# A change to a kernel

A Trainium2 kernel in Tile. Each change is traced through the code before it is run; then its result is given, and at the end why.

## The inputs

From the reference program:

~~~python
D_MODEL = 1024
BATCH = 1
SEQ = 256
DEPTH = 2
HEAD_DIM = 64
ROPE_THETA = 10000.0
EPS = 1e-6
Q_BLOCK = 128
A_HEADS = 4
MOBA_BLOCK = 256
MOBA_TOPK = 3
B_HEADS = 8
B_KV_HEADS = 2
WINDOW = 128
C_HEADS = 4
C_HALF = HEAD_DIM // 2
N_BRANCH = 3
D_FF = 2816
CONV_W = 3
A_W = A_HEADS * HEAD_DIM
B_QW = B_HEADS * HEAD_DIM
B_KVW = B_KV_HEADS * HEAD_DIM
C_W = C_HEADS * HEAD_DIM
IN_SIZES = (A_W, A_W, A_W, B_QW, B_KVW, B_KVW, C_W, C_W, C_W, N_BRANCH * D_MODEL)
IN_COLS = sum(IN_SIZES)
SPLIT_POINTS = tuple(np.cumsum(IN_SIZES)[:-1].tolist())
RWKV_HEADS = 8
RWKV_HEAD_DIM = 64
RWKV_WIDTH = RWKV_HEADS * RWKV_HEAD_DIM
DECAY_LORA = 64
AAA_LORA = 64
GATE_LORA = 128
RWKV_GN_EPS = 64e-5
RWKV_COLS = 3 * RWKV_WIDTH + DECAY_LORA + AAA_LORA + GATE_LORA
CONF_WIDTH = 256
CONF_CONV_WIDTH = 31
CONF_COLS = 2 * CONF_WIDTH
SHORT_WIDTH = 256
SHORT_CONV_WIDTH = 3
SHORT_COLS = 3 * SHORT_WIDTH
N_BRANCHES = 3
GATE_COLS = N_BRANCHES * D_MODEL
N_EXPERTS = 8
TOP_K = 2
def setup_inputs(seed=0):
    out = dict(first_inputs(seed))
    for name, value in second_inputs(seed + 1).items():
        if name != "x":
            out[name + "_2"] = value
    return out
def setup_inputs(seed=0):
    import zlib
    import numpy as np
    out = dict(_drawn_inputs(seed))
    spreads = {}
    factors = {'qn_a': 7.883,
     'kn_a': 8.0,
     'qn_b': 8.0,
     'kn_b': 8.0,
     'sinks': 7.046,
     'qn_c': 3.396,
     'kn_c': 3.256,
     'subln': 3.274,
     'conv_b': 4.725,
     'rwkv_w2_2': 8.0,
     'rwkv_a0_2': 5.546,
     'rwkv_k_k_2': 43.535,
     'rwkv_k_a_2': 7.489,
     'rwkv_ln_g_2': 30.483,
     'rwkv_ln_b_2': 29.517,
     'conf_dw_b_2': 5.206,
     'conf_ln_g_2': 21.696,
     'conf_ln_b_2': 23.408}
    for name, (base, spread) in spreads.items():
        noise = np.random.default_rng([zlib.crc32(name.encode()), seed]).standard_normal(out[name].shape)
        drawn = base * np.exp(spread * noise) if base else spread * noise
        out[name] = __import__('jax').numpy.asarray(drawn.astype(out[name].dtype))
    for name, factor in factors.items():
        out[name] = (out[name] * factor).astype(out[name].dtype)
    return out
~~~

## The kernel

This version passes the check below. Parts that the changes do not touch are left out, as marked.

~~~python
import math
from collections import deque
from contextlib import ExitStack
from itertools import islice
import numpy as np
import concourse.bass as bass
import concourse.tile as tile
from concourse import mybir
from concourse._compat import with_exitstack
F32 = mybir.dt.float32
F32R = mybir.dt.float32r
I32 = mybir.dt.int32
AF = mybir.ActivationFunctionType
ALU = mybir.AluOpType
AX = mybir.AxisListType
PSUM = bass.MemoryType.PSUM
T = 256
D = 1024
FF = 2816
NEG = -1.0e30
RAW_BUFS = 3
RAW_MOE = 7
G2_BUFS = 12
AT_RESULTS = 1
GA = 2
GS = 2
S2_BUFS = 9
B4_BUFS = 7
NORM_AT = 9
NTAP = 1
LAG_M = 2
LAG_T = 1
G_S0 = 1
G_S1 = 1
G_S2 = 1
G_S3 = 1
G_S4 = 1
G_F1 = 0
G_F2 = 1
G_F3 = 0
G_F4 = 1
G_LAST = 1
LAG_F = 2
RATE = 1.05
START_B = 20
M2_BUFS = 11
HL_BUFS = 8
ALPHA = (2.0 * 2) ** 0.25
DECAY_C = math.exp(-0.5)
# ... lines 50 to 65 left out
CST = {}
# ... lines 67 to 72 left out
CST_N = _o
def constants():
    c = np.zeros((128, CST_N), np.float32)
    def put(n, a):
        lo, hi = CST[n]
        c[:, lo:hi] = a
# ... lines 79 to 119 left out
def units(w, kt, cols):
    k, n = w.shape[-2:]
    lead = w.shape[:-2]
    a = w.reshape(lead + (k // (128 * kt), kt, 128, n // cols, cols))
    nl = len(lead)
    a = a.transpose(tuple(range(nl)) + (nl + 3, nl, nl + 2, nl + 1, nl + 4))
    return np.ascontiguousarray(a).reshape(lead + (-1, 128, kt * cols))
def funits(w):
    u = units(w, 8, 256)
    a = u.reshape(u.shape[:-1] + (8, 2, 128))
    return np.ascontiguousarray(a.swapaxes(-3, -2)).reshape(u.shape)
def colvec(v):
    return np.ascontiguousarray(v.reshape(-1, 128).T)
QB_PERM = [0, 4, 1, 5, 2, 6, 3, 7]
def prep(inp):
# ... lines 135 to 150 left out
    o["w1"] = np.concatenate(u + [g.reshape(2, 12, 128, 2048), wp, wo, wu, wd], 1)
    bc = [a[n][:, QB_PERM] if n == "sinks" else a[n] for n in BC1]
    o["bc1"] = np.concatenate(bc, 1)
    cw = a["conv_w"].reshape(2, 3, 2, 22, 128).transpose(0, 4, 1, 3, 2).reshape(2, 128, 132)
# ... lines 155 to 195 left out
class Kern:
    def __init__(self, ctx, tc, aps):
        self.tc, self.nc, self.a = tc, tc.nc, aps
        nc = self.nc
        E = ctx.enter_context
        self.cp = E(tc.tile_pool(name="cp", bufs=1))
        self.dp = E(tc.tile_pool(name="dp", bufs=1, space=bass.MemoryType.DRAM))
        self.wp = E(tc.tile_pool(name="wp", bufs=1))
        self.mp = E(tc.tile_pool(name="mp", bufs=1))
        self.ps = E(tc.tile_pool(name="ps", bufs=1, space=PSUM))
        self.ident = self.cp.tile([128, 128], F32, name="ident")
        self.cst = self.cp.tile([128, CST_N - 128], F32, name="cst")
        self.fences, self.tail, self.loaded = [], None, False
    def c(self, n):
        return self.ident if n == "ident" else self.cs(CST[n][0], CST[n][1])
    def cs(self, lo, hi):
        return self.cst[:, lo - 128:hi - 128]
    def acc(self, shape, nm="acc"):
        return self.ps.tile(shape, F32, name="acc", bufs=4)
    def mmt(self, shape):
        return self.ps.tile(shape, F32, name="mm", bufs=2)
    def trt(self, shape):
        return self.ps.tile(shape, F32, name="tr", bufs=2)
    def unit(self, src, halves=(0, 1)):
        nc = self.nc
        raw = self.wp.tile([128, 2048], F32, name="wraw", bufs=RAW_BUFS)
        sl = slice(1024 * halves[0], 1024 * halves[-1] + 1024)
        nc.sync.dma_start(raw[:, sl], src[:, sl])
        hl = {}
        fence = self.fences.pop(0) if self.fences else None
        with ExitStack() as ctx:
            self.after(ctx, fence)
            for n in halves:
                h = self.wp.tile([128, 1024], F32R, name="hl", bufs=HL_BUFS)
                l = self.wp.tile([128, 1024], F32R, name="hl", bufs=HL_BUFS)
                self.split(h, l, raw[:, 1024 * n:1024 * n + 1024])
                hl[n] = (h, l)
        def get(c0, n):
            h, l = hl[c0 // 1024]
            c0 %= 1024
            return h[:, c0:c0 + n], l[:, c0:c0 + n]
        return get
    def mm3(self, out, st, mv, start, stop):
        nc = self.nc
        nc.tensor.matmul(out, st[0], mv[0], start=start, stop=False)
        nc.tensor.matmul(out, st[0], mv[1], start=False, stop=False)
        nc.tensor.matmul(out, st[1], mv[0], start=False, stop=stop)
    def split(self, h, l, src, scale=None):
        nc = self.nc
        if scale is None:
            i = nc.scalar.activation(h, src, AF.Copy)
            j = nc.vector.tensor_tensor(l, src, h.bitcast(F32), op=ALU.subtract)
        else:
            i = nc.scalar.activation(h, src, AF.Copy, scale=scale)
            j = nc.vector.scalar_tensor_tensor(l, src, scale, h.bitcast(F32), op0=ALU.mult, op1=ALU.subtract)
        return i, j
    def after(self, ctx, fence):
        for f in filter(None, fence or ()):
            ctx.enter_context(self.tc.issue_after(f.ins))
    def rsq(self, ss, n, eps, name):
        nc = self.nc
        shp = list(ss.shape)
        big = shp[-1] > 16
        name, nb = ("big", 1) if big else (name, 2)
        v = self.gp.tile(shp, F32, name=name + "_v", bufs=nb)
        s = self.gp.tile(shp, F32, name=name + "_s", bufs=nb)
        r = self.gp.tile(shp, F32, name=name + "_r", bufs=nb)
# ... lines 263 to 270 left out
    def rsq1(self, ss, n, eps):
        nc = self.nc
        v, s, r = [self.mp.tile([128, 1], F32, name="rsq1" + z, bufs=4) for z in "vsr"]
        nc.vector.tensor_scalar(v, ss, 1.0 / n, eps, op0=ALU.mult, op1=ALU.add)
        nc.scalar.activation(s, v, AF.Sqrt)
        nc.vector.reciprocal(r, s)
        nc.vector.scalar_tensor_tensor(s, r, v, r, op0=ALU.mult, op1=ALU.mult)
        nc.vector.tensor_scalar(s, s, -0.5, 1.5, op0=ALU.mult, op1=ALU.add)
        nc.vector.tensor_tensor(r, r, s, op=ALU.mult)
        return r
    def transpose_x(self, src):
        nc = self.nc
        h = self.mp.tile([128, 8, T], F32R, name="xTh", bufs=1)
        l = self.mp.tile([128, 8, T], F32R, name="xTl", bufs=1)
        for a in range(2):
            for hf in range(2):
                p = (self.trt if a == 0 else self.mmt)([128, 4, 128])
                for k in range(4):
                    nc.tensor.transpose(p[:, k], src[a, hf][:, k * 128:k * 128 + 128], self.c("ident"))
                sl = (slice(None), slice(4 * hf, 4 * hf + 4), slice(128 * a, 128 * a + 128))
                ins = self.split(h[sl], l[sl], p)
        self.fences = [self.tail, ins]
        return h, l
    def rows(self, src, eng=None):
        g = [self.s2() for _ in range(2)]
        for hf in range(2):
            (eng or self.nc.gpsimd).dma_start(g[hf], src[:, hf * 512:hf * 512 + 512].to_broadcast([128, 512]))
        return g
    def rms_T(self, x, gain):
        nc = self.nc
        xs = {}
        for a in range(2):
            ss = self.mp.tile([128, 3], F32, name="ss", bufs=2)
# ... lines 304 to 311 left out
    def s2(self):
        return self.mp.tile([128, 512], F32, name="s2", bufs=S2_BUFS)
    def s2v(self):
        return self.s2().rearrange("p (a b) -> p a b", a=2)
    def load_x(self, gain):
        self.x, self.gain = {}, None
        for a in range(2):
            for h in range(2):
                self.x[a, h] = self.s2()
                self.nc.sync.dma_start(self.x[a, h], self.a["x"][a * 128:a * 128 + 128, h * 512:h * 512 + 512])
            if a == 0:
                if gain is not None:
                    self.gain = self.rows(gain, self.nc.sync)
                self.nc.sync.dma_start(self.ident, self.a["cst"][:, 0:128])
    def load_cst(self):
        if not self.loaded:
            self.nc.sync.dma_start(self.cst, self.a["cst"][:, 128:])
        self.loaded = True
    def ws(self, out, u, xT, kts, col):
        for n, k in enumerate(kts):
            self.mm3(out, u(k * 256 + col, 128), (xT[0][:, n], xT[1][:, n]), n == 0, n == len(kts) - 1)
    def fm_chunks(self, p, u, xT):
        for m in range(2):
            for h in range(2):
                for k in range(4 * h, 4 * h + 4):
                    self.mm3(p[:, m], u(m * 1024 + k * 128, 128), (xT[0][:, k], xT[1][:, k]), k == 0, k == 7)
                yield
    def fm_pair(self, u, xT, bank=None):
        p = (bank or self.mmt)([128, 2, T])
        for _ in self.fm_chunks(p, u, xT):
            pass
        return p
    def tgt(self):
        return self.gp.tile([128, 2, T], F32, name="tg", bufs=self.tg_bufs)
    def gate(self, src):
        u = self.unit(src)
        tg = self.tgt()
        p = self.fm_pair(u, self.xT)
        self.nc.scalar.activation(tg, p, AF.Tanh, scale=0.5)
        return tg
    def merge(self, m, u, yT, k0, kn, tg, acc=True):
        nc = self.nc
        p = self.trt([128, 2, T])
        for f in range(2):
            self.ws(p[:, f], u, yT, range(k0, k0 + kn), f * 128)
        nc.vector.scalar_tensor_tensor(tg, tg, 1.0, p, op0=ALU.add, op1=ALU.mult)
        if m is None:
            return tg
        nc.vector.tensor_tensor(m, m, tg, op=ALU.add)
        return m
    def w_out(self, srcs, ms):
        accs = [self.acc([128, 512]) for _ in range(4)]
        n = len(srcs)
        m = ms(0)
        for j, s in enumerate(srcs):
            mh, ml = self.hl_pair()
            self.tail = self.split(mh, ml, m, 0.5)
            u = self.unit(s)
            if j + 1 < n:
                m = ms(j + 1)
            self.xs_unit(accs, u, (mh, ml), j == 0, j == n - 1)
        return accs
    def xs_unit(self, accs, u, xT, first, last):
        order = [(k, a, hf) for k in range(2) for a in range(2) for hf in range(2)]
        if last:
            order.sort(key=lambda q: q[1:])
        for k, a, hf in order:
            ts = slice(a * 128, a * 128 + 128)
            self.mm3(accs[2 * a + hf], (xT[0][:, k, ts], xT[1][:, k, ts]), u(k * 1024 + hf * 512, 512),
                     first and k == 0, last and k == 1)
    def norm_rope(self, ps, a, nh, d, ct, st, dst):
        nc = self.nc
# ... lines 384 to 386 left out
        ss = self.ap_.tile([128, 16], F32, name="hss", bufs=2)
# ... lines 388 to 402 left out
    def rope_tabs(self, bc, eng):
        nc = self.nc
        rp = self.pp.tile([128, 2, 2 * 96], F32, name="rope", bufs=1)
        eng.dma_start(rp, self.a["rope"])
        tabs = {}
        for nm, d, gl in (("a", 64, ("qn_a", "kn_a")), ("b", 64, ("qn_b",)), ("bk", 64, ("kn_b",)),
                          ("c", 32, ("qn_c", "kn_c"))):
            ct = self.pp.tile([128, 2, len(gl), d], F32, name="ct" + nm, bufs=1)
            st = self.pp.tile([128, 2, len(gl), d], F32, name="st" + nm, bufs=1)
            tab = rp.rearrange("p a (s e) -> p a s e", s=2)
            o = 0 if d == 64 else 64
            for gi, g in enumerate(gl):
                lo, hi = BC1[g]
# ... lines 416 to 423 left out
    def heads4(self, heads, masks, scale, sink=None):
        nc = self.nc
        mx = self.ap_.tile([128, 4, 2], F32, name="mx", bufs=2)
        nb = self.ap_.tile([128, 4, 2], F32, name="nb", bufs=2)
        den = self.ap_.tile([128, 4, 2], F32, name="den", bufs=2)
        r = self.ap_.tile([128, 4, 2], F32, name="rden", bufs=2)
        P = self.ap_.tile([128, 4, 384], F32, name="P", bufs=2)
# ... lines 431 to 447 left out
        if sink is not None:
            es = self.ap_.tile([128, 4, 2], F32, name="es", bufs=2)
# ... lines 450 to 454 left out
    def pT(self, p, eng):
        nc = self.nc
        t = self.trt([128, 3, 128])
        for b in range(3):
            nc.tensor.transpose(t[:, b, :], p[:, b * 128:(b + 1) * 128], self.c("ident"))
        o = self.ap_.tile([128, 3, 128], F32, name="pT", bufs=3)
        if eng:
            nc.scalar.activation(o, t, AF.Copy)
        else:
            nc.vector.tensor_copy(o, t)
        return o
    def attn_prep(self, i, eng):
        nc, a_ = self.nc, self.a
        bc = self.pp.tile([128, BC1_N], F32, name="bc1", bufs=1)
        eng.dma_start(bc, a_["bc1"][i:i + 1].to_broadcast([128, BC1_N]))
        B = lambda n: bc[:, BC1[n][0]:BC1[n][1]]
        tabs = self.rope_tabs(bc, eng)
        lp = self.pp.tile([128, 2, 32], F32, name="lp", bufs=1)
        l2 = self.pp.tile([128, 2], F32, name="l2", bufs=1)
        nlam = self.pp.tile([128, 1], F32, name="nlam", bufs=1)
# ... lines 475 to 481 left out
        sg = self.pp.tile([128, 64], F32, name="sg", bufs=1)
        nc.vector.tensor_scalar(sg, B("subln"), 1.0 - lam_init, None, op0=ALU.mult)
        return B, tabs, nlam, sg
    def attn_layer(self, i):
# ... lines 486 to 488 left out
        with ctx:
            self.ap_ = ctx.enter_context(self.tc.tile_pool(name="ap%d" % i, bufs=1))
# ... lines 491 to 498 left out
            V = self.ap_.tile([128, 2, 640], F32, name="V", bufs=1)
            QA = self.ap_.tile([128, 5, T], F32, name="Q", bufs=2)
            QB = self.ap_.tile([128, 5, T], F32, name="Q", bufs=2)
            QC = self.ap_.tile([128, 5, T], F32, name="Q", bufs=2)
            late = deque()
            def to_T(src, nb, dst, b0, a):
                def f():
                    p = self.trt([128, nb, 128])
                    for b in range(nb):
                        nc.tensor.transpose(p[:, b], src[:, b * 128:(b + 1) * 128], self.c("ident"))
                    nc.scalar.activation(dst[:, b0:b0 + nb, a * 128:(a + 1) * 128], p, AF.Copy)
                late.append(f)
            def project(us, n, a):
                p = self.acc([128, n])
                ts = slice(a * 128, a * 128 + 128)
                for k in range(8):
                    self.mm3(p, (xT[0][:, k, ts], xT[1][:, k, ts]),
                             us[k * n // 2048](k * n % 2048, n), k == 0, k == 7)
                while len(late) > LAG_T:
                    late.popleft()()
                return p
            for g, (tab, nh, d, Q, b0) in enumerate((("a", 8, 64, QA, 0), ("b", 8, 64, QB, 0), ("bk", 2, 64, QB, 4),
                                                     ("c", 16, 32, QC, 0))):
                us = us0 if g == 0 else [self.unit(w[i, 2 * g + kh]) for kh in range(2)]
                if g == 1 and self.masks is None:
                    self.masks = self.pp.tile([128, 2, 384], F32, name="masks", bufs=1)
# ... lines 525 to 536 left out
            yh = self.ap_.tile([128, 8, T], F32R, name="yTh", bufs=1)
            yl = self.ap_.tile([128, 8, T], F32R, name="yTl", bufs=1)
            self.yT = (yh, yl)
            def hd(Q, qb, kb, base, n):
                return Q[base:base + n, qb, :], Q[base:base + n, kb, :]
            def plain(heads, mk, scale, sink, vcols, kt0):
                P, r = self.heads4(heads, self.masks[:, mk], scale, sink)
                yield
# ... lines 545 to 557 left out
            def diff(hp):
# ... lines 559 to 561 left out
                rl = self.ap_.tile([128, 4, 2], F32, name="rl", bufs=2)
# ... lines 563 to 584 left out
            def fill(n):
                for j, b in list(islice(gates, n)):
                    tg[j][b] = self.gate(w[i, 9 + 3 * j + b])
# ... lines 588 to 604 left out
            ss = self.ap_.tile([128, 8], F32, name="ycs", bufs=1)
# ... lines 606 to 617 left out
            def merged(j):
                u = self.unit(w[i, 21 + j])
                m = None
                for b, (k0, kn) in enumerate(((0, 2), (2, 4), (6, 2))):
                    m = self.merge(m, u, tuple(z[:, k0:k0 + kn] for z in self.yT), k0, kn, tg[j][b])
                return m
            self.hl_pair = lambda: [self.ap_.tile([128, 2, T], F32R, name=n, bufs=1) for n in ("mh", "ml")]
# ... lines 625 to 628 left out
    def mlp_layer(self, i):
# ... lines 630 to 632 left out
        fp = ctx.enter_context(self.tc.tile_pool(name="fp%d" % i, bufs=1))
        gain = self.rows(a_["gain1"][i, 1:2])
        col = fp.tile([128, COL1_N], F32, name="col1", bufs=1)
# ... lines 636 to 638 left out
        with ctx:
# ... lines 640 to 642 left out
            for j in range(22):
# ... lines 644 to 652 left out
                if j % 2 == 0:
                    gt = (fp.tile([128, 2, T], F32R, name="gh", bufs=2), fp.tile([128, 2, T], F32R, name="gl", bufs=2))
# ... lines 655 to 665 left out
    def glu(self, fp, g, v, gh, gl):
        nc = self.nc
        n = g.shape[-1]
        th = fp.tile([128, n], F32, name="th", bufs=2)
        nc.scalar.activation(th, g, AF.Tanh, scale=0.5)
        nc.vector.scalar_tensor_tensor(th, th, 1.0, g, op0=ALU.add, op1=ALU.mult)
        nc.vector.scalar_tensor_tensor(th, th, 0.5, v, op0=ALU.mult, op1=ALU.mult)
        self.tail = self.split(gh, gl, th)
    def conv_tap(self, dst, src, taps, n, s, bias=0.0):
        nc = self.nc
        if s == 0:
            nc.scalar.activation(dst, src, AF.Identity, scale=taps[:, n - 1:n], bias=bias)
        else:
            nc.vector.scalar_tensor_tensor(dst[:, s:], src[:, :T - s], taps[:, n - 1 - s:n - s], dst[:, s:],
                                           op0=ALU.mult, op1=ALU.add)
    def hybrid_layer(self, i):
# ... lines 682 to 684 left out
        with ctx:
            rp = self.rp = ctx.enter_context(self.tc.tile_pool(name="rp%d" % i, bufs=1))
            self.gp, self.tg_bufs = rp, 14
            col = rp.tile([128, COL2_N], F32, name="col2", bufs=1)
            nc.gpsimd.dma_start(col, a_["col2"][i])
            C = lambda n: col[:, COL2[n][0]:COL2[n][1]]
            lora = rp.tile([128, 2, 512], F32, name="lora", bufs=1)
            nc.gpsimd.dma_start(lora, a_["lora"][i].rearrange("p (s n) -> p s n", s=2))
            bsel = rp.tile([4, 2, 128], F32, name="bsel", bufs=1)
            nc.gpsimd.dma_start(bsel, a_["bsel"].rearrange("p (f m) -> p f m", f=2))
            hc = rp.tile([128, 14 + 8 + 8 + 62 + 4], F32, name="hc", bufs=1)
# ... lines 696 to 698 left out
            V = nc.vector
# ... lines 700 to 707 left out
            rst = rp.tile([128, 512], F32, name="rst", bufs=1)
# ... lines 709 to 711 left out
            spill = self.dp.tile([128, 4, 512], F32, name="spill", bufs=1)
# ... lines 713 to 716 left out
            ytiles = lambda: (rp.tile([128, 4, T], F32R, name="yTh", bufs=1), rp.tile([128, 4, T], F32R, name="yTl", bufs=1))
            yT2 = yh, yl = ytiles()
            def shifted(p, f0, dst):
                for m in range(2):
                    f = f0 + m
                    nc.scalar.activation(dst[:, m], p[:, m], AF.Identity, scale=om[:, f:f + 1])
                    V.scalar_tensor_tensor(dst[:, m, 1:], p[:, m, :T - 1], C("mu")[:, f:f + 1], dst[:, m, 1:],
                                           op0=ALU.mult, op1=ALU.add)
# ... lines 725 to 731 left out
            def projections(g):
                def post(n, f0):
                    def f(p):
                        tl[g][n] = rp.tile([128, 2, T], F32, name="krv"[n - 1] + "t", bufs=1)
                        shifted(p, f0 + 2 * g, tl[g][n])
                    return f
                return [(w[i, 3 * g + n], post(n, f0)) for n, f0 in ((1, 4), (2, 0), (3, 8))]
            def conf_a(p):
                d["th"] = self.tgt()
                nc.scalar.activation(d["th"], p, AF.Tanh, scale=0.5)
            def conf_b(p):
                d["u"] = self.tgt()
                V.scalar_tensor_tensor(d["u"], d["th"], 1.0, p, op0=ALU.add, op1=ALU.mult)
                d["cv"] = self.tgt()
                for s in range(31):
                    for m in range(2):
                        taps.append((d["cv"][:, m], d["u"][:, m], dwh[:, 31 * m:31 * m + 31], 31, s, C("dw_b")[:, m:m + 1]))
            taps = []
            def conv(n):
                for t in taps[:n]:
                    self.conv_tap(*t)
                del taps[:n]
            def short_a(p):
                d["gc"] = self.tgt()
                nc.scalar.activation(d["gc"], p, AF.Copy)
            def short_b(p):
                q = self.tgt()
                V.tensor_tensor(q, d["gc"], p, op=ALU.mult)
                d["sy"] = self.tgt()
                for m in range(2):
                    for s in range(3):
                        self.conv_tap(d["sy"][:, m], q[:, m], C("sdw")[:, 3 * m:3 * m + 3], 3, s)
            def short_c(p):
                V.tensor_tensor(d["sy"], d["sy"], p, op=ALU.mult)
                self.split(yh[:, 2:4], yl[:, 2:4], d["sy"])
# ... lines 767 to 787 left out
            def gate(j):
                def f(p):
                    t = self.tgt()
                    nc.scalar.activation(t, p, AF.Tanh, scale=0.5)
                    tg[j].append(t)
                return f
            def early_merge(j):
                def f():
                    u = self.unit(w[i, 24 + j], (0,))
                    m = self.merge(None, u, tuple(z[:, 0:2] for z in yT2), 0, 2, tg[j][1])
                    ms.append(self.merge(m, u, tuple(z[:, 2:4] for z in yT2), 2, 2, tg[j][2]))
                return f
# ... lines 800 to 821 left out
            S = stream(jobs)
            gs = [self.rwkv_group(g, tl[g], pq, lora, bsel, rst, C, hw0, ha0, hka, oka) for g in range(2)]
            credit = [0.0, 0.0]
            def fill():
                credit[0] += RATE
                credit[1] += NTAP
                conv(int(credit[1]))
                credit[1] %= 1
                while credit[0] >= 1:
                    next(S, None)
                    credit[0] -= 1
# ... lines 833 to 844 left out
            def merged(j):
                u = self.unit(w[i, 24 + j], (1,))
                return self.merge(ms[j], u, self.yT, 4, 4, tg[j][0])
            self.hl_pair = lambda: [rp.tile([128, 2, T], F32R, name="m2", bufs=M2_BUFS) for n in range(2)]
# ... lines 849 to 853 left out
    def rwkv_group(self, g, tl, pq, lora, bsel, rst, C, hw0, ha0, hka, oka):
        nc, V, rp = self.nc, self.nc.vector, self.rp
        k, r, v = tl[1], tl[2], tl[3]
        HF = (slice(0, 64), slice(64, 128))
        fc = lambda z: z.rearrange("p f (c t) -> p (f c) t", t=64)
        big = lambda n: rp.tile([128, 8, 128], F32, name="b4", bufs=B4_BUFS)
        med = lambda n: rp.tile([128, 8, 64], F32, name="m2", bufs=M2_BUFS)
        def lo(sl, x):
            p = self.acc([128, 2, T])
            for m in range(2):
                f = 2 * g + m
                nc.tensor.matmul(p[:, m], lora[sl, x, f * 128:(f + 1) * 128], pq[sl, x], start=True, stop=True)
            return p
        F = range(2 * g, 2 * g + 2)
# ... lines 868 to 878 left out
        L = self.s2v()
# ... lines 880 to 883 left out
        nc.scalar.activation(Pv, L, AF.Exp, scale=-1.0)
        PC = rp.tile([128, 8, 1], F32, name="PC", bufs=2)
# ... lines 886 to 893 left out
        rn = rp.tile([4, T], F32, name="rn", bufs=1)
        t8 = rp.tile([4, T], F32, name="t8", bufs=1)
# ... lines 896 to 914 left out
        BE, KR = big("BE"), big("KR")
# ... lines 916 to 929 left out
        MN = []
# ... lines 931 to 940 left out
        BT = big("BT")
# ... lines 942 to 954 left out
        SV = [med("SV%d" % h) for h in range(2)]
# ... lines 956 to 966 left out
        def tiles(out, lhs, rhs):
            for c in range(8):
                for h, sl in enumerate(HF):
                    nc.tensor.matmul(out[sl, c], lhs(h, sl, c), rhs(h, sl, c), start=True, stop=True)
# ... lines 971 to 978 left out
        for l in range(1, 6):
            p = self.acc([128, 8, 64])
            tiles(p, lambda h, sl, c: MN[h][sl, c, 0:64], lambda h, sl, c: Ti[sl, c])
            X = med("X")
# ... lines 983 to 993 left out
        KT = med("KT")
# ... lines 995 to 998 left out
        W = med("W")
# ... lines 1000 to 1007 left out
        S = None
        cf = lambda z, c: z.rearrange("p (f c) t -> p f c t", f=2)[:, :, c]
        for c in range(4):
# ... lines 1011 to 1020 left out
            if c < 3:
# ... lines 1022 to 1025 left out
                Sn = rp.tile([128, 2, 64], F32, name="S", bufs=3)
                pc = cf(PC, c).to_broadcast([128, 2, 64])
                if c == 0:
                    V.tensor_tensor(Sn, ps, pc, op=ALU.mult)
                else:
                    V.tensor_tensor(Sn, ps, S, op=ALU.add)
                    V.tensor_tensor(Sn, Sn, pc, op=ALU.mult)
# ... lines 1033 to 1042 left out
            if c < 3:
                S = Sn
# ... lines 1045 to 1054 left out
        for m, f in enumerate(F):
            nc.scalar.activation(ob[:, m], ob[:, m], AF.Identity, scale=C("ln_g")[:, f:f + 1], bias=C("ln_b")[:, f:f + 1])
        V.tensor_tensor(ob, ob, bv, op=ALU.add)
        V.tensor_tensor(ob, ob, lo(slice(0, 128), 1), op=ALU.mult)
        self.o_rwkv.append(ob)
    def head_sum(self, sq):
        s = self.trt([4, T])
        sel = self.c("sel4").rearrange("p (f h) -> p f h", f=2)
        for m in range(2):
            self.nc.tensor.matmul(s, sel[:, m], sq[:, m], start=m == 0, stop=m == 1)
        return s
    def head_bcast(self, bsel, r):
        p = self.acc([128, 2, T])
        for m in range(2):
            self.nc.tensor.matmul(p[:, m], bsel[:, m], r, start=True, stop=True)
        return p
    def post_ln(self, i, n, accs):
        nc, V = self.nc, self.nc.vector
        mp = self.mp
        x = self.x
        g, b = [self.rows(self.a["bc2"][i, 2 * n + s:2 * n + s + 1]) for s in range(2)]
        for a in range(2):
            st = mp.tile([128, 2, 6], F32, name="bnst", bufs=2)
            mv = mp.tile([128, 2], F32, name="mv", bufs=2)
            for hf in range(2):
                if accs is not None:
                    V.scalar_tensor_tensor(x[a, hf], x[a, hf], ALPHA, accs[2 * a + hf], op0=ALU.mult, op1=ALU.add)
                V.bn_stats(st[:, hf], x[a, hf])
            V.bn_aggr(mv, st)
            r = self.rsq1(mv[:, 1:2], 1.0, 1e-5)
            for hf in range(2):
                V.scalar_tensor_tensor(x[a, hf], x[a, hf], mv[:, 0:1], g[hf], op0=ALU.subtract, op1=ALU.mult)
            for hf in range(2):
                V.scalar_tensor_tensor(x[a, hf], x[a, hf], r, b[hf], op0=ALU.mult, op1=ALU.add)
    def ffn_layer(self, i):
        nc = self.nc
        w = self.a["wf"]
        ctx = ExitStack()
        with ctx:
            fp = ctx.enter_context(self.tc.tile_pool(name="ff", bufs=1))
# ... lines 1095 to 1097 left out
            for j in range(22):
                p = self.fm_pair(self.unit(w[j]), xT, (self.mmt, self.trt)[j % 2])
                if j % 2 == 0:
                    gt = (fp.tile([128, 2, T], F32R, name="gh", bufs=2), fp.tile([128, 2, T], F32R, name="gl", bufs=2))
# ... lines 1102 to 1110 left out
    def moe_layer(self, i):
# ... lines 1112 to 1114 left out
        xp = x
        xT = self.transpose_x(xp)
        ctx = ExitStack()
        with ctx:
            ep = self.ep = ctx.enter_context(self.tc.tile_pool(name="ep", bufs=1))
            self.moe = dict(w=w)
            self.raws = [self.wp.tile([128, 2048], F32, name="wraw", bufs=RAW_BUFS) for n in range(RAW_BUFS)]
            self.raws += [ep.tile([128, 2048], F32, name="raw%d" % n, bufs=1) for n in range(RAW_MOE - RAW_BUFS)]
            self.hls = [[self.wp.tile([128, 1024], F32R, name="hl", bufs=HL_BUFS) for p in range(2)] for n in range(4)]
            t_ = lambda shape, n, dt=F32, b=1: ep.tile(shape, dt, name=n, bufs=b)
            xh = self.mp.tile([128, 2, D], F32R, name="xTh", bufs=1)
            xl = self.mp.tile([128, 2, D], F32R, name="xTl", bufs=1)
            p = self.trt([16, T])
            for k in range(8):
                nc.tensor.matmul(p, self.rhl[:, k], xT[0][:, k], start=k == 0, stop=k == 7, skip_group_check=True)
                if k < 7:
                    nc.tensor.matmul(p[0:8], self.rhl[:, k, 0:8], xT[1][:, k], start=False, stop=False,
                                     skip_group_check=True)
            q = self.mmt([8, T])
# ... lines 1134 to 1143 left out
            for a in range(2):
                for h in range(2):
                    sl = slice(h * 512, h * 512 + 512)
                    nc.scalar.activation(xh[:, a, sl], xp[a, h], AF.Copy)
                    nc.gpsimd.tensor_tensor(xl[:, a, sl], xp[a, h], xh[:, a, sl].bitcast(F32), op=ALU.subtract)
            lj = lg[:, :, None, :].to_broadcast([128, 2, 8, 8])
            li = lg[:, :, :, None].to_broadcast([128, 2, 8, 8])
# ... lines 1151 to 1168 left out
            V.tensor_scalar(pos, pos, -1.0, None, op0=ALU.add)
            self.iota2 = t_([128, 128], "iota2")
            V.tensor_scalar(self.iota2, self.c("iota"), 128.0, None, op0=ALU.add)
            self.moe.update(x=(xh, xl), pos=pos)
            self.first = dict(D=t_([128, 2, 128], "D", F32R), E=t_([128, 2, 128], "E", F32R),
                              x=[t_([128, 4, 2, 128], "x%d" % n, F32R) for n in range(2)],
                              xx=[t_([128, 4, 2, 64], "xx%d" % n, F32R) for n in range(2)],
                              y=[[t_([128, 512], "y%d%d" % (hf, n), F32R) for n in range(2)] for hf in range(2)])
            self.py = [self.mmt([128, 512]) for hf in range(2)]
            for n in range(RAW_MOE):
                self.load(n)
            self.nsplit = 0
            cnt = t_([128, 8], "cnt", I32)
            p = self.trt([128, 8])
            for a in range(2):
                nc.tensor.matmul(p, self.c("ones"), s[2][:, a], start=a == 0, stop=a == 1)
            V.tensor_copy(cnt, p)
            z = self.gather(0, self.first, 0)
            next(z)
            with ExitStack() as q:
                self.after(q, [self.onehot])
                for n in range(2):
                    self.split_unit()
            deque(z, 0)
            fence = ExitStack()
            self.after(fence, [self.gathered])
            tm, mm_ = t_([128, 2, 8], "tm"), t_([128, 2, 2], "mm_")
            for n in range(2):
                V.tensor_tensor(tm, lg, s[n], op=ALU.mult)
                V.tensor_reduce(mm_[:, n], tm, axis=AX.X, op=ALU.add)
            ee, w1 = t_([128, 2], "ee"), t_([128, 2], "w1")
            V.tensor_tensor(ee, mm_[:, 1], mm_[:, 0], op=ALU.subtract)
            nc.scalar.activation(ee, ee, AF.Exp)
            V.tensor_scalar(w1, ee, 1.0, None, op0=ALU.add)
# ... lines 1203 to 1207 left out
            V.tensor_tensor(We, We, tm, op=ALU.add)
            self.moe.update(We=We)
            for q in xp.values():
                nc.scalar.activation(q, q, AF.Copy, scale=ALPHA)
            fence.close()
            regs = [nc.values_load(cnt[0:1, e:e + 1], min_val=0, max_val=T) for e in range(8)]
            for e in range(8):
                with self.tc.If(regs[e] > 64) as c1:
                    with self.tc.If(regs[e] > 128) as c2:
                        with self.tc.If(regs[e] > 192) as c3:
                            self.expert(e, "full", "full")
                        with c3.Else():
                            self.expert(e, "full", "half")
                    with c2.Else():
                        self.expert(e, "full")
                with c1.Else():
                    self.expert(e, "half")
            self.results(self.first)
            self.combine(7, self.first)
        self.post_ln(i, 1, None)
    def load(self, n):
        if n < 8 * 33:
            self.nc.sync.dma_start(self.raws[n % RAW_MOE], self.moe["w"][n // 33, n % 33])
    def split_unit(self):
        n = self.nsplit
        self.nsplit += 1
        if n < 8 * 33:
            for h in range(2):
                self.split(*self.hls[2 * (n % 2) + h], self.raws[n % RAW_MOE][:, 1024 * h:1024 * h + 1024])
            self.load(n + RAW_MOE)
    def next_unit(self):
        n = self.turn
        self.turn += 1
        if self.nsplit < n + 2:
            self.split_unit()
        def get(c0, w):
            return [z[:, c0 % 1024:c0 % 1024 + w] for z in self.hls[2 * (n % 2) + c0 // 1024]]
        return get
    def g2(self, n):
        return self.ep.tile([128, 4, 2, n], F32R, name="gx", bufs=G2_BUFS)
    def gather(self, e, b, s0, kind="full"):
        nc, V = self.nc, self.nc.vector
        m = self.moe
        n = 128 if kind == "full" else 64
        for a in range(2):
            self.onehot = V.tensor_scalar(b["D"][:, a, 0:n], (self.iota2 if s0 else self.c("iota"))[:, :n],
                            m["pos"][:, a, e:e + 1], None, op0=ALU.is_equal)
        for k0 in range(0, 8, 4):
            for part in range(2):
                p = self.trt([128, 4, n])
                for k in range(4):
                    for a in range(2):
                        nc.tensor.matmul(p[:, k], m["x"][part][:, a, (k0 + k) * 128:(k0 + k + 1) * 128],
                                         b["D"][:, a, 0:n], start=a == 0, stop=a == 1)
                nc.scalar.activation(b["x"][k0 // 4][:, :, part, 0:n], p, AF.Copy)
                if "xx" in b:
                    self.gathered = nc.scalar.activation(b["xx"][k0 // 4][:, :, part], p[:, :, 0:64], AF.Copy)
                yield
    def back(self, b, kind):
        nc = self.nc
        if kind == "half":
            nc.vector.tensor_copy(b["D"][:, :, 64:128], b["D"][:, :, 0:64])
        p = self.trt([128, 2, 128])
        for a in range(2):
            nc.tensor.transpose(p[:, a], b["D"][:, a].bitcast(F32), self.c("ident"))
        nc.scalar.activation(b["E"], p, AF.Copy)
    def combine(self, e, b, pieces=range(4)):
        nc = self.nc
        for q in pieces:
            a, hf = q // 2, q % 2
            p = self.trt([128, 512])
            for n in range(2):
                nc.tensor.matmul(p, b["E"][:, a], b["y"][hf][n], start=n == 0, stop=n == 1)
            xv = self.x[a, hf]
            nc.vector.scalar_tensor_tensor(xv, p, self.moe["We"][:, a, e:e + 1], xv, op0=ALU.mult, op1=ALU.add)
    def slots(self, kind, out, st, mv, start, stop):
        nc = self.nc
        if kind == "full":
            self.mm3(out, (st[:, 0], st[:, 1]), mv, start, stop)
        else:
            both = lambda: nc.tensor.matmul(out, st.rearrange("p a b -> p (a b)"), mv[0], start=start, stop=stop,
                                            skip_group_check=True)
            if start:
                both()
            nc.tensor.matmul(out[0:64], st[:, 0], mv[1], start=False, stop=False, skip_group_check=True)
            if not start:
                both()
    def expert(self, e, *kinds):
        nc, V, ep = self.nc, self.nc.vector, self.ep
        self.turn = 33 * e
        self.nsplit = 33 * e + (2 if e == 0 else 1)
        blocks = [self.first]
        if len(kinds) == 2:
            b = dict(D=ep.tile([128, 2, 128], F32R, name="D2", bufs=1), E=ep.tile([128, 2, 128], F32R, name="E2", bufs=1),
                     x=[self.g2(128 if kinds[1] == "full" else 64) for _ in range(2)])
            deque(self.gather(e, b, 128, kinds[1]), 0)
            blocks.append(b)
        GT = [[] for _ in blocks]
        xs = [b["xx" if kind == "half" and "xx" in b else "x"] for b, kind in zip(blocks, kinds)]
        def up(n):
            ps = [[None] * 2 for _ in blocks]
# ... lines 1309 to 1316 left out
            for kind, q, G in zip(kinds, ps, GT):
                th = self.s2()[:, :n * 128]
                if kind == "full":
                    nc.scalar.activation(th, q[0], AF.Tanh, scale=0.5)
                    V.scalar_tensor_tensor(th, th, 1.0, q[0], op0=ALU.add, op1=ALU.mult)
                    V.scalar_tensor_tensor(th, th, 0.5, q[1], op0=ALU.mult, op1=ALU.mult)
# ... lines 1323 to 1325 left out
                    t = self.g2(128)
                    self.split(t[:, :n, 0], t[:, :n, 1], p)
                else:
                    t2 = self.s2()[:, :n * 128]
                    nc.scalar.activation(th, q[0], AF.Copy)
# ... lines 1331 to 1335 left out
                    th = self.s2()[:, :n * 64].rearrange("p (f t) -> p f t", f=n)
                    nc.scalar.activation(th, p[:, 0], AF.Tanh, scale=0.5)
                    V.scalar_tensor_tensor(th, th, 1.0, p[:, 0], op0=ALU.add, op1=ALU.mult)
                    V.scalar_tensor_tensor(th, th, 0.5, p[:, 1], op0=ALU.mult, op1=ALU.mult)
                    t = self.g2(64)
                    self.split(t[:, :n, 0], t[:, :n, 1], th)
                G += [t[:, f] for f in range(n)]
        for g in range(6):
            up(4 if g < 5 else 2)
            if g == AT_RESULTS and e > 0:
                self.results(self.first)
            if g >= 2 and e > 0:
                self.combine(e - 1, self.first, (g - 2,))
        for b, kind in zip(blocks, kinds):
            self.back(b, kind)
        nxt = self.gather(e + 1, self.first, 0) if e < 7 else iter(())
        py = [self.py if n == 0 else [self.acc([128, 512]) for hf in range(2)] for n in range(len(blocks))]
        for n in range(11):
            u = self.next_unit()
            if n >= GA and (n - GA) % GS == 0:
                next(nxt, None)
            for k in range(2):
                kk = 2 * n + k
# ... lines 1359 to 1361 left out
        if len(kinds) == 2:
# ... lines 1363 to 1365 left out
            for hf in range(2):
                self.split(b["y"][hf][0], b["y"][hf][1], py[1][hf])
            self.combine(e, b)
    def results(self, b):
        for hf in range(2):
            self.split(b["y"][hf][0], b["y"][hf][1], self.py[hf])
    def block2(self, layers, nof=False):
        nc = self.nc
        self.load_cst()
        for i in layers:
            if i == 1:
                r = self.cp.tile([128, 8, 8], F32, name="router")
                nc.gpsimd.dma_start(r, self.a["router"].rearrange("p (k e) -> p k e", k=8))
                self.rhl = self.cp.tile([128, 8, 16], F32R, name="rhl")
                self.split(self.rhl[:, :, 0:8], self.rhl[:, :, 8:16], r)
            self.hybrid_layer(i)
            if nof:
                return
            if i == 0:
                self.ffn_layer(i)
            else:
                self.moe_layer(i)
    def store_x(self, out):
        for (a, h), t in self.x.items():
            self.nc.sync.dma_start(out[a * 128:a * 128 + 128, h * 512:h * 512 + 512], t)
    def block1(self, layers):
        with self.tc.tile_pool(name="pp", bufs=1) as self.pp:
            self.pre = self.masks = None
            for i in layers:
                self.attn_layer(i)
                if i + 1 in layers:
                    self.pre = self.attn_prep(i + 1, self.nc.gpsimd)
                self.mlp_layer(i)
@with_exitstack
def tile_kernel(ctx, tc, aps, out, b1=(0, 1), b2=(0, 1), nof=False):
    k = Kern(ctx, tc, aps)
    k.load_x(aps["gain1"][0, 0:1] if 0 in b1 else None)
    k.block1(b1)
    k.block2(b2, nof)
    k.store_x(out)
def kernel(**inputs):
    import concourse.bacc as _bacc
    from concourse.bass_utils import run_bass_kernel_spmd as _run
    arrays = prep(inputs)
    nc = _bacc.Bacc("TRN2", target_bir_lowering=False, num_devices=1)
    aps = {n: nc.dram_tensor(f"in_{n}_dram", v.shape, mybir.dt.from_np(v.dtype), kind="ExternalInput").ap()
           for n, v in arrays.items()}
    out = nc.dram_tensor("out_0_dram", (T, D), F32, kind="ExternalOutput").ap()
    with tile.TileContext(nc) as tc:
        tile_kernel(tc, aps, out)
    r = _run(nc, [{f"in_{n}_dram": v for n, v in arrays.items()}], core_ids=[0])
    return r.results[0]["out_0_dram"].reshape(1, T, D)
~~~

## The check

Each version is built for the chip and then run in the instruction-level simulator with its race detector on. The run must end, and the outputs must be finite and agree with the reference within bounds. A version can fail by a data race, a semaphore race, a deadlock, NaN or inf, wrong values, a read of memory that it has not written, or a refusal by the build. The simulator fills memory that was never written with NaN and refuses most reads of bytes that still belong to an earlier tile. Tile gives a tile its slot at its first write; tiles of one tag take their slots in the order in which the code first writes them, while other ready work may be reordered; a deadlock over slots is found when the kernel is built.

## Change 1, to the kernel above

~~~diff
--- before.py
+++ after.py
@@ -29,6 +29,7 @@
 NORM_AT = 9
 NTAP = 1
 LAG_M = 2
+EXTRA = 4
 LAG_T = 1
 G_S0 = 1
 G_S1 = 1
@@ -240,11 +241,11 @@
         nc.tensor.matmul(out, st[0], mv[0], start=start, stop=False)
         nc.tensor.matmul(out, st[0], mv[1], start=False, stop=False)
         nc.tensor.matmul(out, st[1], mv[0], start=False, stop=stop)
-    def split(self, h, l, src, scale=None):
+    def split(self, h, l, src, scale=None, eng=None):
         nc = self.nc
         if scale is None:
             i = nc.scalar.activation(h, src, AF.Copy)
-            j = nc.vector.tensor_tensor(l, src, h.bitcast(F32), op=ALU.subtract)
+            j = (eng or nc.vector).tensor_tensor(l, src, h.bitcast(F32), op=ALU.subtract)
         else:
             i = nc.scalar.activation(h, src, AF.Copy, scale=scale)
             j = nc.vector.scalar_tensor_tensor(l, src, scale, h.bitcast(F32), op0=ALU.mult, op1=ALU.subtract)
@@ -1121,6 +1122,12 @@
             self.raws = [self.wp.tile([128, 2048], F32, name="wraw", bufs=RAW_BUFS) for n in range(RAW_BUFS)]
             self.raws += [ep.tile([128, 2048], F32, name="raw%d" % n, bufs=1) for n in range(RAW_MOE - RAW_BUFS)]
             self.hls = [[self.wp.tile([128, 1024], F32R, name="hl", bufs=HL_BUFS) for p in range(2)] for n in range(4)]
+            self.extra = [[ep.tile([128, 1024], F32, name="gx", bufs=G2_BUFS) for h in range(2)] for n in range(EXTRA)]
+            for n in range(RAW_MOE + EXTRA):
+                self.load(n)
+            self.nsplit = 0
+            for n in range(2):
+                self.split_unit(nc.gpsimd)
             t_ = lambda shape, n, dt=F32, b=1: ep.tile(shape, dt, name=n, bufs=b)
             xh = self.mp.tile([128, 2, D], F32R, name="xTh", bufs=1)
             xl = self.mp.tile([128, 2, D], F32R, name="xTl", bufs=1)
@@ -1175,21 +1182,12 @@
                               xx=[t_([128, 4, 2, 64], "xx%d" % n, F32R) for n in range(2)],
                               y=[[t_([128, 512], "y%d%d" % (hf, n), F32R) for n in range(2)] for hf in range(2)])
             self.py = [self.mmt([128, 512]) for hf in range(2)]
-            for n in range(RAW_MOE):
-                self.load(n)
-            self.nsplit = 0
             cnt = t_([128, 8], "cnt", I32)
             p = self.trt([128, 8])
             for a in range(2):
                 nc.tensor.matmul(p, self.c("ones"), s[2][:, a], start=a == 0, stop=a == 1)
             V.tensor_copy(cnt, p)
-            z = self.gather(0, self.first, 0)
-            next(z)
-            with ExitStack() as q:
-                self.after(q, [self.onehot])
-                for n in range(2):
-                    self.split_unit()
-            deque(z, 0)
+            deque(self.gather(0, self.first, 0), 0)
             fence = ExitStack()
             self.after(fence, [self.gathered])
             tm, mm_ = t_([128, 2, 8], "tm"), t_([128, 2, 2], "mm_")
@@ -1225,16 +1223,28 @@
             self.results(self.first)
             self.combine(7, self.first)
         self.post_ln(i, 1, None)
+    def raw(self, n):
+        if RAW_MOE <= n < RAW_MOE + EXTRA:
+            return self.extra[n - RAW_MOE]
+        r = self.raws[(n if n < RAW_MOE else n - EXTRA) % RAW_MOE]
+        return [r[:, 0:1024], r[:, 1024:2048]]
     def load(self, n):
-        if n < 8 * 33:
-            self.nc.sync.dma_start(self.raws[n % RAW_MOE], self.moe["w"][n // 33, n % 33])
-    def split_unit(self):
+        src = self.moe["w"][n // 33, n % 33]
+        if RAW_MOE <= n < RAW_MOE + EXTRA:
+            for h, r in enumerate(self.raw(n)):
+                self.nc.sync.dma_start(r, src[:, h * 1024:h * 1024 + 1024])
+        else:
+            self.nc.sync.dma_start(self.raws[(n if n < RAW_MOE else n - EXTRA) % RAW_MOE], src)
+    def split_unit(self, eng=None):
         n = self.nsplit
         self.nsplit += 1
         if n < 8 * 33:
-            for h in range(2):
-                self.split(*self.hls[2 * (n % 2) + h], self.raws[n % RAW_MOE][:, 1024 * h:1024 * h + 1024])
-            self.load(n + RAW_MOE)
+            for h, r in enumerate(self.raw(n)):
+                self.split(*self.hls[2 * (n % 2) + h], r, eng=eng)
+            if not RAW_MOE <= n < RAW_MOE + EXTRA:
+                n += RAW_MOE + (EXTRA if n < RAW_MOE else 0)
+                if n < 8 * 33:
+                    self.load(n)
     def next_unit(self):
         n = self.turn
         self.turn += 1
~~~

### Trace

1. Hunks in order.
- `EXTRA = 4`: new constant.
- `split` gains `eng`; the unscaled subtract can run on another engine.
- `moe_layer` head: `self.extra`, 4 x 2 tiles `[128, 1024]` F32 in pool `ep`, tag `gx`, `bufs=G2_BUFS` (12); loads of units 0 to 10; two `split_unit(nc.gpsimd)`.
- `moe_layer` middle: the 7 loads, `nsplit = 0`, `next(z)` and the fence on `self.onehot` go; gather 0 is drained at once.
- New `raw(n)`; `load` maps units onto `raws` or `extra` and loses its bound test; `split_unit` takes `eng` and chooses the next load.

2. Unit to buffer map. Does each split read the unit loaded for it? `raw(n)`: 0 to 6 give `raws[n]`, 7 to 10 give `extra[n-7]`, n >= 11 gives `raws[(n-4)%7]`.
- Split 0 reads `raws[0]`, then loads 0+7+4 = 11 into `raws[(11-4)%7]` = `raws[0]`.
- Split 6 loads 17 into `raws[13%7]` = `raws[6]`.
- Splits 7 to 10 read `extra[0..3]` and load nothing.
- Split 11 reads `raws[0]` and loads 18 into `raws[14%7]` = `raws[0]`.
- Split 100 reads `raws[96%7]` = `raws[5]`, loaded by split 93 into the same index, and loads 107 into `raws[103%7]` = `raws[5]`.
- Split 256 loads 263, the last unit (`w[7, 32]`); split 257 gives 264, stopped by `if n < 8 * 33`.
Loads cover 0 to 10 at the head, 11 to 17 from splits 0 to 6, 18 to 263 from splits 11 to 256. Each unit is loaded once, into the buffer just read, and Tile orders the reload after the split's reads.

3. The lost bound in `load`. Its callers are the head loop (n up to 10) and the guarded call, so `n // 33` stays at most 7.

4. Branch consistency. `expert` resets `self.turn = 33 * e` and `self.nsplit = 33 * e + (2 if e == 0 else 1)`. The head still splits units 0 and 1, matching the 2. For e = 0, `next_unit` at n = 0 tests 2 < 2 and splits nothing; n = 1 splits unit 2; n = 32 splits 33, matching `33 * 1 + 1` for expert 1. The map depends on n only, so each of the four branches traces the same loads.

5. GpSimd subtract. `self.split(*self.hls[...], r, eng=eng)` has `l` F32R in SBUF, `src` F32 in SBUF and `h.bitcast(F32)` in SBUF; no PSUM operand. The Trainium skill, page GPSIMD Engine Reference, bars PSUM and lists elementwise work as slower, not illegal. On an F32R output from this engine the Trainium skill does not say; the printed `nc.gpsimd.tensor_tensor(xl[:, a, sl], ...)` has exactly these dtypes and memories. `h` comes from ScalarE and Tile adds that wait. The four new GpSimd ops write four different `l` tiles, none reads another's output, and the later neighbours write `xl`.

6. Writers of `extra`. Each half is filled whole by `dma_start(r, src[:, h * 1024:h * 1024 + 1024])`, F32 to F32 on sync, no cast, before splits 7 to 10 read it. All bytes read are written.

7. Space. `g2(128)` is 4 x 2 x 128 x 4 B = 4096 B per partition; an `extra` tile is 1024 x 4 B = 4096 B. The `gx` slot size and count of 12 stay, so SBUF does not grow.

8. Slots of `gx`. The eight `extra` tiles are written first, before the `If` blocks, and take 8 of 12 slots, leaving 4. Their last readers are splits 7 to 10, inside all four branches of expert 0's nested `If`. An `If` is scheduled as a discrete unit, not interleaved with outside work.

9. Demand inside expert 0. `up` makes one `g2` tile per block per call, six calls, and all stay live in `GT` until the `range(11)` loop. One block needs 6 tiles. Two blocks need 2 (`x=[self.g2(...)...]`) plus 12, which is 14 against 12 in the passing code. That resolves by timing: the two `x` tiles are last read by the matmuls of `up` at g = 5, and the tiles of g = 5 are written after those matmuls, so the peak is 2 + 10 and then 12. The constant 12 is therefore exact for two blocks, with no slack.

10. Can the `extra` slots come free in time? The unit fetches of `up` are in left-out lines 1309 to 1316. The printed counts give 33 units, 11 for the down loop, so 22 for `up`; four per call and two in the last fits `4 if g < 5 else 2`. Unit m is split when unit m-1 is fetched: g = 0 splits 2 to 4, g = 1 splits 5 to 8, g = 2 splits 9 to 12.
- If release happened at the reader inside the branch, two blocks: `x` 2 plus g = 0's 2 tiles fill the 4 free slots; splits 7 and 8 free 4 before g = 1's tiles; splits 9 and 10 free 4 before g = 2's. That would fit.
- A tile's release depends on all its accessors. Here the readers lie in four mutually exclusive branches, and the tile was written outside. The release can follow only the whole `If` unit of expert 0, since one placed in a branch would precede the readers traced in later branches.
With that placement only 4 slots serve the block. In `expert(0, "full", "full")`: `x` takes 2, g = 0 takes 2, and g = 1's `t = self.g2(128)` finds none. Held tiles are freed by the matmuls of `up` at g = 5 or by the down loop, both of which follow g = 1's tiles, or after the `If`. The one-block branches stall at g = 4, the fifth tile. The wait is cyclic in every branch and does not depend on data. How the builder words or classes an unmet slot inside an `If` is not printed.

11. Removed fence. `self.after(q, [self.onehot])` gave only NoSync issue-order edges for the two splits; data edges from loads to splits remain. `self.gathered` is still set by the drained gather before `self.after(fence, [self.gathered])`.

12. Earlier first writes. The `wraw` and `hl` tiles are now written before the router code. Their slots are held by `w_out` units of the hybrid layer, whose readers do not wait on MoE work, so they free. The first-write order inside `hl` is unchanged.

13. Weighing. Index map, written bytes, operand legality and space close in steps 2 to 7. The open fault is steps 8 to 10: eight tiles allocated outside the `If` hold `gx` slots across a block that needs 6 to 12 of them with 4 free. This would be met at build time on every schedule, ahead of any run-time fault. A pass needs per-branch release, under which the counts of step 10 just fit; a plain build refusal is the other possibility. The forecast is a deadlock over slots found when the kernel is built.

Verdict before the run: it deadlocks (chance of passing: 30 in 100).

### Result

The version deadlocked.

~~~text
DeadlockException: Deadlock detected!
Tile gx_17842 (needed by I-17843, InstActivation from kernel.py::247) is waiting for a slot of tag 'gx' (without tag= or offset=, a tile's tag is its name) of pool 'ep' (bufs=12); all of that tag's slots are held by gx_17236, gx_17237, gx_17238, gx_17239, gx_17240, gx_17241, gx_17242, gx_17243, gx_17532, gx_17533, gx_17700, gx_17712.
Tile tr_17979 (needed by I-17980, InstMatmult from kernel.py::1335) is waiting for a slot of tag 'tr' (without tag= or offset=, a tile's tag is its name) of pool 'ps' (bufs=2); all of that tag's slots are held by tr_17837, tr_17849.
Tile s2_18275 (needed by I-18276, InstActivation from kernel.py::1330) is waiting for a slot of tag 's2' (without tag= or offset=, a tile's tag is its name) of pool 'mp' (bufs=9); all of that tag's slots are held by s2_17131, s2_17133, s2_17135, s2_17137, s2_17975, s2_17987, s2_18119, s2_18131, s2_18263.
Tile acc_18342 (needed by I-18349, InstMatmult from kernel.py::241) is waiting for a slot of tag 'acc' (without tag= or offset=, a tile's tag is its name) of pool 'ps' (bufs=4); all of that tag's slots are held by acc_18144, acc_18204, acc_18287, acc_18288.
If the tiles on a line above must be live at the same time, raise bufs= for their tag or give some of them another tag.
  line 1424, in kernel: with tile.TileContext(nc) as tc:
~~~

## Trying a fix

Step 10 found it: gx_17236 to gx_17243 are the eight `extra` tiles, gx_17532, gx_17533, gx_17700 and gx_17712 fill the last four slots, and gx_17842 waits. The repair needs reuse ordered by data, with `extra` bytes rewritten only after their splits, without more space.

~~~diff
--- before.py
+++ after.py
@@ -1123,5 +1123,6 @@
             self.raws += [ep.tile([128, 2048], F32, name="raw%d" % n, bufs=1) for n in range(RAW_MOE - RAW_BUFS)]
             self.hls = [[self.wp.tile([128, 1024], F32R, name="hl", bufs=HL_BUFS) for p in range(2)] for n in range(4)]
-            self.extra = [[ep.tile([128, 1024], F32, name="gx", bufs=G2_BUFS) for h in range(2)] for n in range(EXTRA)]
+            self.gx = [ep.tile([128, 1024], F32R, name="gx", bufs=G2_BUFS) for n in range(G2_BUFS)]
+            self.extra = [[z.bitcast(F32) for z in self.gx[2 * n:2 * n + 2]] for n in range(EXTRA)]
             for n in range(RAW_MOE + EXTRA):
                 self.load(n)
@@ -1255,5 +1256,7 @@
         return get
     def g2(self, n):
-        return self.ep.tile([128, 4, 2, n], F32R, name="gx", bufs=G2_BUFS)
+        z = self.gx[self.ng % G2_BUFS]
+        self.ng += 1
+        return z[:, 0:8 * n].rearrange("p (k s t) -> p k s t", k=4, s=2)
     def gather(self, e, b, s0, kind="full"):
         nc, V = self.nc, self.nc.vector
@@ -1306,4 +1309,5 @@
         nc, V, ep = self.nc, self.nc.vector, self.ep
         self.turn = 33 * e
+        self.ng = 2 * EXTRA
         self.nsplit = 33 * e + (2 if e == 0 else 1)
         blocks = [self.first]
~~~

Twelve lasting tiles fill twelve slots, so `gx` never waits. Two blocks take tiles 8 to 11 for `x` and g = 0, then 0 and 1 after splits 7 and 8, 2 to 7 later, and for g = 5 tiles 8 and 9 after their last matmul. Half-width views stay contiguous. Space is unchanged. The risks are the build's view of F32 DMA writes into F32R tiles, and the split timing, which rests on left-out fetches. Those leave moderate doubt. Chance of passing: 73 in 100.

The patched version was refused by the build.

~~~text
DOES NOT COMPILE: [INTERNAL_ERROR] [NCC_INLA001] Unhandled exception with message: === BIR verification failed ===
Reason: Instruction output is consumed by FP32r matmult I-18493 but is not rounded to FP32r
Instruction: I-17255
Opcode: DMACopy
Instruction Source: (DMACopy: I-17255)Source Kernel "kernel:"File "kernel.py",line 1236
Output index: 0
Argument AP:
Access Pattern: [[1024,128],[1,1024]]
Offset: 0
Memory Location: {gx_17236}@SB<0,148288>(128x4096)#Internal DebugInfo: <gx_17236||[128, 1024]>
[cut]
~~~

### A second try, on top of the first

The first fault is gone: the build got past slot scheduling. The first patch fell short by its own slip, which shows now. DMACopy I-17255, line 1236, writes F32 into gx_17236, a `[128, 1024]` location that FP32r matmult I-18493 reads. `g2` hands that tile to `split` for matmul operands, while `extra` bitcasts it to F32 for `load`; the build demands that such a location's outputs be rounded. The message is cut, so it may name others. All eight tiles behind `extra` have this slip. This repair stores only rounded operands in `gx`. Raw weights therefore stay in the seven F32 `raws`. Units 2 and 3 are split ahead into eight `gx` tiles, four each, as F32R h and l halves, which frees their raws for units 9 and 10. This keeps early loading and the GpSimd subtracts without more space.

~~~diff
--- before.py
+++ after.py
@@ -30,5 +30,5 @@
 NTAP = 1
 LAG_M = 2
-EXTRA = 4
+EXTRA = 2
 LAG_T = 1
 G_S0 = 1
@@ -1124,9 +1124,9 @@
             self.hls = [[self.wp.tile([128, 1024], F32R, name="hl", bufs=HL_BUFS) for p in range(2)] for n in range(4)]
             self.gx = [ep.tile([128, 1024], F32R, name="gx", bufs=G2_BUFS) for n in range(G2_BUFS)]
-            self.extra = [[z.bitcast(F32) for z in self.gx[2 * n:2 * n + 2]] for n in range(EXTRA)]
-            for n in range(RAW_MOE + EXTRA):
+            self.extra = [[self.gx[4 * n + 2 * h:4 * n + 2 * h + 2] for h in range(2)] for n in range(EXTRA)]
+            for n in range(RAW_MOE):
                 self.load(n)
             self.nsplit = 0
-            for n in range(2):
+            for n in range(2 + EXTRA):
                 self.split_unit(nc.gpsimd)
             t_ = lambda shape, n, dt=F32, b=1: ep.tile(shape, dt, name=n, bufs=b)
@@ -1225,26 +1225,18 @@
             self.combine(7, self.first)
         self.post_ln(i, 1, None)
-    def raw(self, n):
-        if RAW_MOE <= n < RAW_MOE + EXTRA:
-            return self.extra[n - RAW_MOE]
-        r = self.raws[(n if n < RAW_MOE else n - EXTRA) % RAW_MOE]
-        return [r[:, 0:1024], r[:, 1024:2048]]
+    def pairs(self, n):
+        if 2 <= n < 2 + EXTRA:
+            return self.extra[n - 2]
+        return self.hls[2 * (n % 2):2 * (n % 2) + 2]
     def load(self, n):
-        src = self.moe["w"][n // 33, n % 33]
-        if RAW_MOE <= n < RAW_MOE + EXTRA:
-            for h, r in enumerate(self.raw(n)):
-                self.nc.sync.dma_start(r, src[:, h * 1024:h * 1024 + 1024])
-        else:
-            self.nc.sync.dma_start(self.raws[(n if n < RAW_MOE else n - EXTRA) % RAW_MOE], src)
+        if n < 8 * 33:
+            self.nc.sync.dma_start(self.raws[n % RAW_MOE], self.moe["w"][n // 33, n % 33])
     def split_unit(self, eng=None):
         n = self.nsplit
         self.nsplit += 1
         if n < 8 * 33:
-            for h, r in enumerate(self.raw(n)):
-                self.split(*self.hls[2 * (n % 2) + h], r, eng=eng)
-            if not RAW_MOE <= n < RAW_MOE + EXTRA:
-                n += RAW_MOE + (EXTRA if n < RAW_MOE else 0)
-                if n < 8 * 33:
-                    self.load(n)
+            for h, (hi, lo) in enumerate(self.pairs(n)):
+                self.split(hi, lo, self.raws[n % RAW_MOE][:, 1024 * h:1024 * h + 1024], eng=eng)
+            self.load(n + RAW_MOE)
     def next_unit(self):
         n = self.turn
@@ -1253,5 +1245,5 @@
             self.split_unit()
         def get(c0, w):
-            return [z[:, c0 % 1024:c0 % 1024 + w] for z in self.hls[2 * (n % 2) + c0 // 1024]]
+            return [z[:, c0 % 1024:c0 % 1024 + w] for z in self.pairs(n)[c0 // 1024]]
         return get
     def g2(self, n):
@@ -1309,6 +1301,6 @@
         nc, V, ep = self.nc, self.nc.vector, self.ep
         self.turn = 33 * e
-        self.ng = 2 * EXTRA
-        self.nsplit = 33 * e + (2 if e == 0 else 1)
+        self.ng = 4 * EXTRA
+        self.nsplit = 33 * e + (2 + EXTRA if e == 0 else 1)
         blocks = [self.first]
         if len(kinds) == 2:
~~~

Only ScalarE, VectorE and GpSimd results typed F32R now enter `gx`, so no raw DMA output reaches a matmul there. Head splits 0 to 3 load units 7 to 10; expert 0 starts at `nsplit` 4 and splits unit 4 at fetch 3. Two blocks write tiles 8 to 11 first and reach 0 to 7 from g = 1 on, likely after units 2 and 3 are multiplied. A further hidden refusal remains possible, but the counts close. Chance of passing: 86 in 100.

The patched version passed the check.

The pass confirms that twelve lasting tiles, reused in data order, cure the slot fault, and that F32R-only contents cure the refusal; it was not run on a chip. Both tries' order of reuse rests on left-out fetches in `up`. "This keeps early loading" is too broad: 11 units are loaded before the `If` chain, against 13 in the change and 9 before it. Rotation may add waits that free slots would not.

## Why change 1 failed

Tiles live together must fit `bufs`, and a slot held from before an `If` cannot be counted on to return at its last reader inside it. The original kernel wrote no `gx` tile outside `expert`. The first patch met a second rule, from its refusal: the output of a DMA such as this weight load, into a location that an FP32r matmul reads, must be rounded. Before it, `extra` had F32 tiles of its own.

On a chip. The build stops while the instructions are being ordered, so no program exists and nothing reaches a chip.

The trace in hindsight. Right outcome. Steps 8 and 10 decided it: 8 held, 4 free, stall at g = 1 after 2 + 2. Step 10's late release is borne out as far as the message goes: its `s2` and `acc` lines likely show work beyond splits 7 to 10 already placed, while all eight tiles still held their slots.

Step 9 overstates with "exact for two blocks, with no slack". By the printed code the first units of the `range(11)` loop read only g = 0's tiles, and the matmuls of g = 5 need not wait for the tiles of g = 3 and 4, so fewer than 12 slots could serve; the patched version, which uses all twelve, does not test this. Step 10's stall of the one-block branches at g = 4, and so "cyclic in every branch", was not run and is doubtful for the same reason. Step 10 also counts `gx` alone: the deadlock message shows `tr`, `s2` and `acc` full as well behind the waiting `gx` tile, which likely kept the later matmuls of `up`, and with them the down loop, from being placed. Both steps rested on left-out lines of `up`.

Step 13's condition for a pass, per-branch release, was not met. The patched version needs no such release, since its twelve tiles keep their slots. The result settled the doubt over class: a deadlock.

To carry over. When new tiles written before an `If` borrow a tag that a branch also uses, subtract them from the slots and count the branch's live tiles call by call, without assuming a slot returns right at its last reader. If storage is shared instead, check what each writer of an FP32r matmul's operand stores.
